# A change to a kernel

A Trainium2 kernel in raw Bass. Each change is traced through the code before it is run; then its result is given, and at the end why.

## The inputs

From the reference program:

~~~python
D_MODEL = 1024
BATCH = 1
SEQ = 2048
DEPTH = 1
HEAD_DIM = 64
N_HEADS_A = 8
N_HEADS_B = 8
WIDTH_A = N_HEADS_A * HEAD_DIM
WIDTH_B = N_HEADS_B * HEAD_DIM
MIX_WIDTH = WIDTH_A + WIDTH_B
IN_SIZES = (WIDTH_A, WIDTH_A, WIDTH_A, WIDTH_B, WIDTH_B, WIDTH_B, MIX_WIDTH)
IN_COLS = sum(IN_SIZES)
DILATED_CONFIGS = ((128, 1), (512, 4), (2048, 16))
BLK = 128
N_BUCKETS = 32
MAX_DISTANCE = 2048
LN_EPS = 1e-5
DEEPNORM_ALPHA = (2.0 * DEPTH) ** 0.25
DEEPNORM_BETA = (8.0 * DEPTH) ** -0.25
kernel_name = "hybrid_dilated_stickbreaking_deepnorm"
_drawn_inputs = setup_inputs
def setup_inputs(seed: int = 0) -> dict:
    key = jax.random.key(seed)
    ks = jax.random.split(key, 10)
    x = jax.random.normal(ks[0], (BATCH, SEQ, D_MODEL), jnp.float32)
    ln0_g = 1.0 + 0.02 * jax.random.normal(ks[1], (D_MODEL,), jnp.float32)
    ln0_b = 0.02 * jax.random.normal(ks[2], (D_MODEL,), jnp.float32)
    col_scale = np.ones((IN_COLS,), np.float32)
    offs = np.concatenate([[0], np.cumsum(IN_SIZES)])
    col_scale[offs[2]:offs[3]] = DEEPNORM_BETA
    col_scale[offs[5]:offs[6]] = DEEPNORM_BETA
    w_in = (jax.random.normal(ks[3], (DEPTH, D_MODEL, IN_COLS), jnp.float32)
            * (D_MODEL ** -0.5) * jnp.asarray(col_scale))
    w_out = (jax.random.normal(ks[4], (DEPTH, MIX_WIDTH, D_MODEL), jnp.float32)
             * (MIX_WIDTH ** -0.5) * DEEPNORM_BETA)
    b_out = 0.02 * jax.random.normal(ks[5], (DEPTH, D_MODEL), jnp.float32)
    ln_g = 1.0 + 0.02 * jax.random.normal(ks[6], (DEPTH, D_MODEL), jnp.float32)
    ln_b = 0.02 * jax.random.normal(ks[7], (DEPTH, D_MODEL), jnp.float32)
    rel_bias = 0.5 * jax.random.normal(ks[8], (N_BUCKETS, N_HEADS_A), jnp.float32)
    return {"x": x, "ln0_g": ln0_g, "ln0_b": ln0_b, "w_in": w_in, "w_out": w_out,
            "b_out": b_out, "ln_g": ln_g, "ln_b": ln_b, "rel_bias": rel_bias}
def setup_inputs(seed=0):
    import zlib
    import numpy as np
    out = dict(_drawn_inputs(seed))
    spreads = {}
    factors = {'ln0_b': 2.73, 'b_out': 3.228, 'ln_g': 2.74, 'ln_b': 2.868, 'rel_bias': 8.0}
    for name, (base, spread) in spreads.items():
        noise = np.random.default_rng([zlib.crc32(name.encode()), seed]).standard_normal(out[name].shape)
        drawn = base * np.exp(spread * noise) if base else spread * noise
        out[name] = __import__('jax').numpy.asarray(drawn.astype(out[name].dtype))
    for name, factor in factors.items():
        out[name] = (out[name] * factor).astype(out[name].dtype)
    return out
~~~

## The kernel

This version passes the check below. Parts that the changes do not touch are left out, as marked.

~~~python
from contextlib import ExitStack
import numpy as np
import concourse.bass as bass
from concourse import mybir
F32 = mybir.dt.float32
F32R = mybir.dt.float32r
ALU = mybir.AluOpType
ACT = mybir.ActivationFunctionType
T = 2048
D = 1024
DH = 64
HEADS = 8
WIDTH = HEADS * DH
IN_COLS = 6 * WIDTH + 2 * WIDTH
GATE_COL = 6 * WIDTH
P = 128
KD = D // P
TB = T // P
CH = 512
NCH = T // CH
QB = CH // P
DILATIONS = (1, 4, 16)
# ... lines 23 to 25 left out
TOE = 3 * P
# ... lines 27 to 31 left out
def at(it, per_turn, n):
    return it * per_turn + n
# ... lines 34 to 67 left out
class Memory:
    def __init__(self, nc, stack):
        self.nc, self.stack = nc, stack
        self.semaphores = []
    def sb(self, name, shape, dtype=F32):
        return self.stack.enter_context(self.nc.sbuf_tensor(name, shape, dtype))
    def ps(self, name, shape=(P, CH)):
        return self.stack.enter_context(self.nc.psum_tensor(name, list(shape), F32))
    def ring(self, name, n, shape, dtype=F32):
        return [self.sb(f"{name}{i}", shape, dtype) for i in range(n)]
    def banks(self, name, n):
        return [self.ps(f"{name}{i}") for i in range(n)]
    def sems(self, name, n):
        return [self.sem(f"{name}{i}") for i in range(n)]
    def sem(self, name):
        self.semaphores.append(self.stack.enter_context(self.nc.semaphore(name)))
        return self.semaphores[-1]
SEGMENTS = (("qk", 3 * WIDTH, 2 * WIDTH, 8), ("vb", 5 * WIDTH, 0, 4), ("va", 2 * WIDTH, 0, 4),
            ("gate", GATE_COL + WIDTH, WIDTH, 4), ("qk", 0, 0, 8), ("gate", GATE_COL, 0, 4))
TILES = [(kind, row + P * j, j) for kind, _, row, tiles in SEGMENTS for j in range(tiles)]
W_TILES = 20
A_TILES = len(TILES) - W_TILES
def front_phase(nc, x, w_tiles, ln_g, ln_b, rel_bias, onehot, toe_d, qk_hi_d, qk_lo_d, gate_d, va_d, dv_d,
                vend_d, wa_d, h_d, ident, mv, rstd, h_hi, h_lo):
    LEAD = 3
    STEPS = NCH * KD
    X_SLOTS, W_SLOTS, ST_SLOTS, ACC_SLOTS, T_SLOTS, V_SLOTS = 8, 3, 2, 4, 2, 2
# ... lines 95 to 112 left out
    with ExitStack() as stack:
# ... lines 114 to 132 left out
        x_loaded = m.sems("x_loaded", X_SLOTS)
# ... lines 134 to 142 left out
        w_first_loaded = m.sems("w_first_loaded", LEAD)
        wa_loaded, wa_stored = m.sems("wa_raw_loaded", A_SLOTS), m.sems("wa_stored", A_SLOTS)
# ... lines 145 to 152 left out
        st_stored = m.sems("st_stored", ST_SLOTS)
# ... lines 154 to 163 left out
        def _(sp):
# ... lines 165 to 169 left out
            def load_w(t):
                if t >= LEAD:
                    sp.wait_ge(w_split, t)
                done = w_first_loaded[t] if t < LEAD else w_loaded
                sp.dma_start(raw_of(t), w_tiles[t]).then_inc(done, 16)
# ... lines 175 to 188 left out
            def store(n):
# ... lines 190 to 193 left out
                done = st_stored[n % ST_SLOTS]
                hi, lo = st[n % ST_SLOTS][:, 0:CH], st[n % ST_SLOTS][:, CH:2 * CH]
                if kind == "qk":
                    sp.dma_start(qk_hi_d[row:row + P, cols], hi).then_inc(done, 16)
                    sp.dma_start(qk_lo_d[row:row + P, cols], lo).then_inc(done, 16)
                elif kind == "gate":
                    sp.dma_start(gate_d[row:row + P, cols], lo).then_inc(done, 16)
                elif kind == "vb":
                    sp.dma_start(dv_d[cols, 2 * j:2 * j + 2, :].rearrange("(b p) h x -> p b (h x)", p=P),
                                 st[n % ST_SLOTS][:].rearrange("p (b y) -> p b y", b=QB)).then_inc(done, 16)
                else:
                    src = st[n % ST_SLOTS][:].rearrange("p (b h x) -> p b h x", b=QB, h=2)
                    for hh in range(2):
                        sp.dma_start(va_d[2 * j + hh, cols, :, :].rearrange("(b p) a d -> p b (a d)", p=P),
                                     src[:, :, hh, :]).then_inc(done, 16)
# ... lines 209 to 254 left out
            for slot in range(ST_SLOTS):
                sp.wait_ge(st_stored[slot], stored_by(len(GROUPS) - ST_SLOTS + slot))
            sp.wait_ge(vend_stored, 16 * 2)
            sp.wait_ge(h_stored, 16 * 4)
            for slot in range(A_SLOTS):
                sp.wait_ge(wa_stored[slot], 32 * A_TILES // A_SLOTS)
        @block.gpsimd
        def _(pool):
# ... lines 263 to 293 left out
        def _(pe):
# ... lines 295 to 366 left out
        def _(act):
# ... lines 368 to 370 left out
            def high_w(t):
# ... lines 372 to 375 left out
                if t >= W_SLOTS:
                    act.wait_ge(proj_done, max(n for n, (u, _) in enumerate(GROUPS) if u == t - W_SLOTS) + 1)
                act.activation(w_hi[w_slot(t)][:], raw_of(t), ACT.Copy).then_inc(w_hi_done, 1)
            def normed(s):
                g, k = divmod(s, KD)
                act.wait_ge(tp_done, s + 1)
                act.activation(tp[s % T_SLOTS][:], tp[s % T_SLOTS][:], ACT.Identity,
                               scale=g_col[:, k:k + 1], bias=b_col[:, k:k + 1]).then_inc(full_done, 1)
                act.wait_ge(full_done, s + 1)
                act.activation(h_hi[g][:, k, :], tp[s % T_SLOTS][:], ACT.Copy).then_inc(hi_done, 1)
            def first(n):
# ... lines 387 to 389 left out
                if kind in ("vb", "va"):
                    v = V_INDEX[n]
                    act.wait_ge(vtp_done, v + 1)
                    dst = st[n % ST_SLOTS][:].bitcast(F32R).rearrange("p (q x) -> p q x", x=2 * DH)
                    src = vtp[v % V_SLOTS][:].rearrange("p (q d) -> p q d", d=DH)
                    act.activation(dst[:, :, 0:DH], src, ACT.Copy).then_inc(first_done, 1)
# ... lines 396 to 424 left out
            for n in range(MAIN, len(GROUPS)):
# ... lines 426 to 443 left out
                if n == VB_LAST + 2:
                    act.wait_ge(vend_tp, 1)
                    act.activation(vend_t[:], tp[0][0:2 * TB, :], ACT.Copy).then_inc(vend_copied, 1)
        @block.vector
        def _(dve):
# ... lines 449 to 469 left out
            def second(n):
                kind = KIND[n]
                dve.wait_ge(first_done, n + 1)
                if kind in ("vb", "va"):
                    v = V_INDEX[n]
                    dst = st[n % ST_SLOTS][:].rearrange("p (q x) -> p q x", x=2 * DH)
                    src = vtp[v % V_SLOTS][:].rearrange("p (q d) -> p q d", d=DH)
# ... lines 477 to 479 left out
                hi, lo = st[n % ST_SLOTS][:, 0:CH], st[n % ST_SLOTS][:, CH:2 * CH]
# ... lines 481 to 485 left out
            def out_of_acc(n):
# ... lines 487 to 491 left out
                if KIND[n] == "va":
# ... lines 493 to 546 left out
                    dve.tensor_tensor(wa_slot(a, 0).bitcast(F32R), wa_slot(a, 0), wa_slot(a, 1),
                                      ALU.subtract).then_inc(wa_split, 1)
        return m.semaphores
class HeadTiles:
    QK_LOADS = 5
    FIRST_LOADS = 2 * QK_LOADS
    def __init__(self, nc, stack, h_hi, h_lo):
# ... lines 554 to 569 stand in the diff
                                     (self.q_hi2, 0, qk_hi_d, q), (self.q_hi2, DH, qk_hi_d, q),
                                     (self.q_lo0, 0, qk_lo_d, q)):
            sp.dma_start(tile[par][half:half + DH, cols].bitcast(F32), src[bass.ds(row, DH), cols]) \
                .then_inc(loaded, 16)
    def load_bias(self, sp, toe_d, head, par):
        for c in range(3):
            flat = toe_d[c, bass.ds(head, 1), :, :].rearrange("o a b -> o (a b)")
            band = flat[:, P - 1:P - 1 + P * (TOE - 1)].rearrange("o (i u) -> (o i) u", u=TOE - 1)
            sp.dma_start(self.bias[par][:, c, :], band[:, 0:2 * P]).then_inc(self.bias_loaded[par], 16)
def stick_phase(nc, spent, heads, a_stored, y_stored, h_hi, h_lo, wa_d, h_d, qk_hi_d, qk_lo_d, gate_d, dv_d, vend_d,
                toe_d, selector, mask, ident, y_d):
    QB_STEPS = NCH * (NCH + 1) // 2 * QB
    UNITS = [(h, g, c) for h in range(HEADS) for g in range(NCH) for c in range(g, -1, -1)]
    STEPS = len(UNITS) * QB
# ... lines 584 to 586 left out
    W_SLOTS, W_IN, Z_SLOTS, T_SLOTS, PART_SLOTS, Q_SLOTS = 12, 4, 2, 2, 4, 3
# ... lines 588 to 590 left out
    FIRST = KD * 3
    H_PIECES = 4
    def keys(n):
# ... lines 594 to 598 left out
    def deal():
        vector = [0.11 + 0.00225 * keys(n) + (0.06 + 0.001 * (CH - P * first_block(n))) for n in range(STEPS)]
        tensor = [0.00091 * keys(n) + 0.00132 * (CH - P * first_block(n)) for n in range(STEPS)]
        low, high = 0.5, 4.0
        for _ in range(50):
# ... lines 604 to 608 left out
        done, out = 0.227 * FIRST, []
        for v, t in zip(vector, tensor):
            done += max(high * v - t, 0.0)
            out.append(min(A_STEPS, int(done / 0.227 + 0.5)))
# ... lines 613 to 617 left out
    def a_group(a):
        kind, row, _ = TILES[W_TILES + a % A_TILES]
# ... lines 620 to 623 left out
    with ExitStack() as stack:
        m = Memory(nc, stack)
        wa_hi = m.ring("wa_hi", 2, [P, KD, P], F32R)
        wa_lo = m.ring("wa_lo", 2, [P, KD, P], F32R)
        st = m.ring("st_a", 2, [P, 2 * CH])
        k_both = m.ring("kb_both", 2, [P, T], F32R)
        q_hi2 = m.ring("qb_hi2", Q_SLOTS, [P, CH], F32R)
        q_lo0 = m.ring("qb_lo0", Q_SLOTS, [P, CH], F32R)
        dv = m.ring("dv", 2, [P, TB, 2 * DH], F32R)
        v_end = m.ring("v_end", 2, [QB, NCH, 2 * DH], F32R)
# ... lines 634 to 645 left out
        k_loaded = [m.sems(f"kb{par}_loaded", NCH) for par in range(2)]
        dv_loaded = [m.sems(f"dv{par}_loaded", NCH) for par in range(2)]
        q_loaded, gate_loaded = m.sems("qb_loaded", Q_SLOTS), m.sems("b_gate_loaded", 2)
        v_end_loaded = m.sems("v_end_loaded", 2)
        sel_loaded, mask_loaded, sel_done = m.sem("sel_loaded"), m.sem("mask_loaded"), m.sem("sel_done")
        zeros_set, q_zeros_set = m.sem("b_zeros_set"), m.sem("b_q_zeros_set")
        wa_loaded, h_loaded = m.sems("wa_loaded", 2), m.sems("h_loaded", 2)
        a_done, a_first, a_second = m.sem("a_done"), m.sem("a_first"), m.sem("a_second")
# ... lines 654 to 659 left out
        def _(sp):
# ... lines 661 to 669 left out
            def load_q(n):
# ... lines 671 to 674 left out
                for dst, src in ((q_hi2[n % Q_SLOTS][0:DH, :], qk_hi_d), (q_hi2[n % Q_SLOTS][DH:P, :], qk_hi_d),
                                 (q_lo0[n % Q_SLOTS][0:DH, :], qk_lo_d)):
                    sp.dma_start(dst.bitcast(F32), src[row:row + DH, cols]).then_inc(q_loaded[n % Q_SLOTS], 16)
# ... lines 678 to 689 left out
            def load_gate(n):
                if n >= 2:
                    sp.wait_ge(y_done, n - 1)
                h, g = divmod(n, NCH)
                sp.dma_start(gate[n % 2][:], gate_d[WIDTH + h * DH:WIDTH + (h + 1) * DH, g * CH:(g + 1) * CH]) \
                    .then_inc(gate_loaded[n % 2], 16)
# ... lines 696 to 711 left out
            def store_a(a):
# ... lines 713 to 715 left out
                hi, lo = st[a % 2][:, 0:CH], st[a % 2][:, CH:2 * CH]
                if kind == "qk":
                    sp.dma_start(qk_hi_d[row:row + P, cols], hi).then_inc(a_stored[a % 2], 16)
                    sp.dma_start(qk_lo_d[row:row + P, cols], lo).then_inc(a_stored[a % 2], 16)
                else:
                    sp.dma_start(gate_d[row:row + P, cols], lo).then_inc(a_stored[a % 2], 16)
            def load_first(upto):
                cols = slice(0, T - CH) if upto < NCH else slice(T - CH, T)
                stored = A_TILES * (upto - 1) + 4
                sp.wait_ge(a_done, A_TILES * (NCH - 1))
                sp.wait_ge(a_stored[stored % 2], a_stored_by(stored))
                heads.load_qk(sp, qk_hi_d, qk_lo_d, 0, 0, heads.first_loaded, cols)
            def load_first_bias():
                heads.load_bias(sp, toe_d, 0, 0)
            later = {}
            def plan(s, what, *args):
                later.setdefault(s, []).append((what, args))
# ... lines 733 to 747 left out
            for n in range(GROUPS):
# ... lines 749 to 751 left out
                if n + 2 < GROUPS:
                    plan(LAST[n] + VALUES_LAG + 4, load_gate, n + 2)
# ... lines 754 to 773 left out
            load_gate(0)
            load_gate(1)
            for s in range(STEPS + VALUES_LAG + 8):
                for what, args in later.get(s, ()):
                    what(*args)
        @block.gpsimd
        def _(pool):
            for semaphore in spent:
                pool.sem_clear(semaphore)
            for slot in range(Q_SLOTS):
                pool.memset(q_lo0[slot][DH:P, :].bitcast(F32), 0.0).then_inc(q_zeros_set, 1)
# ... lines 785 to 791 stand in the diff
        @block.tensor
        def _(pe):
            def scores(n):
                (h, g, c), i = UNITS[n // QB], n % QB
                group = h * NCH + g
                if c == g and i == 0:
                    pe.wait_ge(k_loaded[h % 2][g], 32 * (h // 2 + 1))
# ... lines 799 to 801 left out
                width = keys(n)
                q, k = slice(i * P, (i + 1) * P), slice(c * CH, c * CH + width)
                z = z_ps[n % Z_SLOTS][:, 0:width]
                pe.matmul(z, q_hi2[group % Q_SLOTS][:, q], k_both[h % 2][:, k], start=True, stop=False)
                pe.matmul(z, q_lo0[group % Q_SLOTS][:, q], k_both[h % 2][:, k], start=False, stop=True) \
# ... lines 807 to 817 left out
            def values(n):
# ... lines 819 to 830 left out
                cols = slice(first_block(n) * P, CH)
                pe.wait_ge(lo_done, n + 1)
                pe.matmul(o[:, cols], dv[h % 2][:, c * QB + j, :], WT_hi[n % PART_SLOTS][:, cols],
                          start=False, stop=False)
                pe.matmul(o[:, cols], dv[h % 2][:, c * QB + j, :], WT_lo[n % PART_SLOTS][:, cols],
# ... lines 836 to 864 left out
        def _(act):
# ... lines 866 to 872 left out
            def high_part(n):
                cols = slice(first_block(n) * P, CH)
                act.wait_ge(t_done, n + 1)
                if n >= PART_SLOTS:
                    act.wait_ge(av_done, n - PART_SLOTS + 1)
# ... lines 878 to 884 left out
            def first(a):
                act.wait_ge(a_done, a + 1)
                if a >= 2:
                    act.wait_ge(a_stored[a % 2], a_stored_by(a - 2))
# ... lines 889 to 904 left out
        def _(dve):
# ... lines 906 to 920 left out
            def low_part(n):
                cols = slice(first_block(n) * P, CH)
                dve.wait_ge(hi_done, n + 1)
                if n >= PART_SLOTS:
                    dve.wait_ge(av_done, n - PART_SLOTS + 1)
                dve.tensor_tensor(WT_lo[n % PART_SLOTS][:, cols], t_ps[n % T_SLOTS][:, cols],
                                  WT_hi[n % PART_SLOTS][:, cols].bitcast(F32), ALU.subtract).then_inc(lo_done, 1)
# ... lines 928 to 933 left out
            def second(a):
                dve.wait_ge(a_first, a + 1)
                hi, lo = st[a % 2][:, 0:CH], st[a % 2][:, CH:2 * CH]
                if a_group(a)[0] == "qk":
                    dve.tensor_tensor(lo.bitcast(F32R), acc[a % 2][:], hi, ALU.subtract).then_inc(a_second, 1)
                else:
                    dve.tensor_tensor(lo, acc[a % 2][:], hi, ALU.mult).then_inc(a_second, 1)
            dve.memset(zeros[:], 0.0).then_inc(zeros_set, 1)
            dve.wait_ge(zeros_set, 1)
# ... lines 943 to 945 left out
            for s in range(STEPS + VALUES_LAG + 2):
# ... lines 947 to 953 left out
                if s - VALUES_LAG - 1 in LAST:
                    add_halves(LAST.index(s - VALUES_LAG - 1))
    return [a_stored_by(A_GROUPS - 2 + slot) for slot in range(2)], [16 * GROUPS // 2] * 2
def dilated_phase(nc, heads, a_stored, all_stored, b_stored, all_y_stored, qk_hi_d, qk_lo_d, gate_d, va_d, toe_d, ident, y_d):
    TURN_HEADS = 2
    PAIRS = HEADS // TURN_HEADS
    NTILE = TB
    ORDER = (2, 1, 0)
    def tiles_of(c):
        per = TB // DILATIONS[c]
        return [(r * per + n, r, n) for r in range(DILATIONS[c]) for n in range(per)]
    def make_bunches():
        out = []
        for c in ORDER:
            tiles, size = tiles_of(c), (4 if c == 2 else 2)
            for a in range(0, NTILE, size):
                col, bunch = 0, []
                for idx, r, n in tiles[a:a + size]:
                    nk = 1 if n == 0 else 2
                    bunch.append((c, idx, r, n, nk, col))
                    col += nk * P
                out.append((bunch, col))
        return out
    BUNCHES = make_bunches()
    NB = len(BUNCHES)
    STEPS = TURN_HEADS * NB
    OBANKS = 3 * NTILE // 4
    def bank_of(c, idx):
        return ORDER.index(c) * (NTILE // 4) + idx // 4
    LAG_T, LAG_H, LAG_L, LAG_V, LAG_O = 2, 2, 2, 4, 5
# ... lines 984 to 998 stand in the diff
        o_low = m.ring("oa_low", 2, [P, 4, DH])
        rows = m.ring("rows", 2, [P, 3, NTILE, ROW])
        moved = m.sb("moved", [P, 2, NTILE, ROW])
        neg_m = m.sb("neg_m", [P, NTILE])
        diff = m.sb("diff", [P, 3, NTILE])
        weight = m.sb("weight", [P, 3, NTILE])
        den = m.sb("den", [P, 3, NTILE])
        factor = m.sb("factor", [P, 3, NTILE])
        y_pos = m.sb("y_pos", [P, TB, P])
        term = m.sb("term", [P, TB, DH])
        gate = m.sb("gate_a", [P, T])
        s_ps, t_ps = m.banks("s_ps", 2), m.banks("pt_ps", 2)
# ... lines 1011 to 1017 stand in the diff
        pv_done, low_copied, rows_done = m.sem("pv_done"), m.sem("oa_low_copied"), m.sem("rows_done")
        second_moved, first_moved, rows_back = m.sem("second_moved"), m.sem("first_moved"), m.sem("rows_back")
        sp_passed = m.sem("a_sp_passed")
        passed = m.sem("a_passed")
        small, diff_done, weigh_done = m.sem("small_step"), m.sem("diff_done"), m.sem("weigh_done")
        exp_small = m.sem("exp_small")
        pool_step, merged = m.sem("pool_step"), m.sem("merged")
# ... lines 1025 to 1027 left out
        V_LOADS = (2, 4, 2)
        SMALL = 6
        block = stack.enter_context(nc.Block())
        def run_turns(eng, one_step):
            for s in range(STEPS):
                one_step(0, None, s)
            with eng.Fori(1, PAIRS) as it:
                for s in range(STEPS):
                    one_step(it, it - 1, s)
            for s in range(STEPS, STEPS + max(LAG_O, LAST_WEIGH + 2)):
# ... lines 1038 to 1057 stand in the diff
                    sp.dma_start(y_d[bass.ds(pair * P, P), ch * CH:(ch + 1) * CH],
                                 gate[:, ch * CH:(ch + 1) * CH]).then_inc(y_stored, 16)
# ... lines 1060 to 1068 stand in the diff
                sp.sem_inc(sp_passed, 1)
# ... lines 1070 to 1101 stand in the diff
            pe.sem_inc(pt_done, SCORE_SLOTS)
            pe.sem_inc(pv_done, PART_SLOTS)
            pe.sem_inc(y_done, NCH)
            def scores(it, b):
                par, bunch = b // NB, BUNCHES[b % NB][0]
                if b % NB == 0:
                    first = isinstance(it, int) and it == 0
                    if first:
                        pe.wait_ge(heads.zeros_set, par + 1)
                    if first and par == 0:
# ... lines 1112 to 1131 stand in the diff
                last.then_inc(pt_done, 1)
            def values(it, b):
                par, bunch = b // NB, BUNCHES[b % NB][0]
                pe.wait_ge(lo_done, 2 + at(it, STEPS, b + 1))
# ... lines 1136 to 1148 stand in the diff
            def transpose_pair(pair, last_pair=False):
                pe.wait_ge(merged, 1 + at(pair, 2, 1 if last_pair else 2))
                for ch in range(NCH):
                    if last_pair:
                        pe.wait_ge(last_merged, ch + 1)
                    pe.wait_ge(gated, at(pair, NCH, ch + 1))
                    for j in range(4):
# ... lines 1156 to 1161 left out
                if then := behind(it, before, s, STEPS, LAG_T):
                    transpose_weights(*then)
                if then := behind(it, before, s, STEPS, LAG_V):
                    values(*then)
                if s == PAIR_AT and before is not None:
                    transpose_pair(before)
            run_turns(pe, one_step)
# ... lines 1169 to 1182 stand in the diff
            def high_part(it, b):
                width = BUNCHES[b % NB][1]
                act.wait_ge(pt_done, SCORE_SLOTS + at(it, STEPS, b + 1))
                act.wait_ge(pv_done, at(it, STEPS, b + 1))
                act.activation(PT_hi[b % PART_SLOTS][:, 0:width], t_ps[b % 2][:, 0:width], ACT.Copy).then_inc(hi_done, 1)
            def copy_low(it, par, bank, b):
                n = par * OBANKS + bank
                act.wait_ge(pv_done, PART_SLOTS + at(it, STEPS, b + 1))
                act.wait_ge(rows_done, at(it, 2 * OBANKS, n + 1))
                src = o_ps[n % 2][:].rearrange("p (i a d) -> p i a d", i=4, a=2)
                act.activation(o_low[n % 2][:], src[:, :, 1, :], ACT.Copy).then_inc(low_copied, 1)
# ... lines 1194 to 1196 left out
            def one_step(it, before, s):
                if then := behind(it, before, s, STEPS, LAG_O):
                    turn, b = then
                    for bank in BANKS_AFTER[b % NB]:
                        copy_low(turn, b // NB, bank, b)
# ... lines 1202 to 1205 left out
                if s == WEIGH_AT + NB:
# ... lines 1207 to 1213 left out
        def _(dve):
            dve.sem_inc(min_done, 2)
            dve.sem_inc(lo_done, 2)
            dve.sem_inc(rows_done, 2)
            dve.sem_inc(gated, 2)
            def minima(it, b):
                par, bunch = b // NB, BUNCHES[b % NB][0]
                if b % NB == 0:
                    dve.wait_ge(bias_loaded[par], at(it, 48, 48))
                    if not (isinstance(it, int) and it == 0):
                        dve.wait_ge(merged, 1 + at(it, 2, par - 1))
                dve.wait_ge(s_done, at(it, STEPS, b + 1))
                dve.wait_ge(exp_done, at(it, STEPS, b + 1))
# ... lines 1227 to 1233 stand in the diff
            def low_part(it, b):
                width = BUNCHES[b % NB][1]
                dve.wait_ge(hi_done, at(it, STEPS, b + 1))
                dve.wait_ge(pv_done, at(it, STEPS, b + 1))
                dve.tensor_tensor(PT_lo[b % PART_SLOTS][:, 0:width], t_ps[b % 2][:, 0:width],
                                  PT_hi[b % PART_SLOTS][:, 0:width].bitcast(F32), ALU.subtract).then_inc(lo_done, 1)
            def add_halves(it, par, bank, b):
                n = par * OBANKS + bank
                dve.wait_ge(low_copied, 2 + at(it, 2 * OBANKS, n + 1))
                src = o_ps[n % 2][:].rearrange("p (i a d) -> p i a d", i=4, a=2)
                c, quad = ORDER[bank // 4], bank % 4
                dve.tensor_tensor(rows[par][:, c, 4 * quad:4 * quad + 4, 0:DH], src[:, :, 0, :],
                                  o_low[n % 2][:], ALU.add).then_inc(rows_done, 1)
# ... lines 1247 to 1259 left out
            def weigh_sums(it, par):
# ... lines 1261 to 1268 left out
                dve.tensor_tensor(factor[:], weight[:], den[:, 0, :].unsqueeze(1).broadcast_to([P, 3, NTILE]),
# ... lines 1270 to 1276 left out
            def merge_last(ch):
                tiles = slice(4 * ch, 4 * ch + 4)
                out, part = y_pos[:, tiles, DH:P], term[:, tiles, :]
                if ch == 0:
                    dve.wait_ge(merged, 2 * PAIRS)
                    dve.wait_ge(weigh_done, 2 * PAIRS)
                for c in range(3):
                    src = rows[1][:, 0, tiles, 0:DH] if c == 0 else moved[:, c - 1, tiles, 0:DH]
                    share = factor[:, c, tiles].unsqueeze(2).broadcast_to([P, 4, DH])
                    dve.tensor_tensor(out if c == 0 else part, src, share, ALU.mult).then_inc(last_step, 1)
# ... lines 1287 to 1294 left out
            def one_step(it, before, s):
                if s < STEPS:
                    minima(it, s)
                if then := behind(it, before, s, STEPS, LAG_O):
                    turn, b = then
                    for bank in BANKS_AFTER[b % NB]:
                        add_halves(turn, b // NB, bank, b)
                if then := behind(it, before, s, STEPS, LAG_L):
                    low_part(*then)
                for after, small_sums in ((0, weigh_maxima), (1, weigh_sums)):
                    if s == WEIGH_AT + after + NB:
                        small_sums(it, 0)
                    if s == WEIGH_AT + after and before is not None:
                        small_sums(before, 1)
                    if s == STEPS + LAST_WEIGH + after:
# ... lines 1310 to 1314 left out
            for ch in range(NCH):
                merge_last(ch)
                if ch > 0:
                    apply_gate(PAIRS - 1, ch - 1)
            apply_gate(PAIRS - 1, NCH - 1)
        @block.gpsimd
        def _(pool):
            def merge(it, par):
                h = at(it, 2, par)
                pool.wait_ge(weigh_done, h + 1)
                if par == 0:
                    pool.wait_ge(y_done, at(it, NCH, NCH))
                out = y_pos[:, :, par * DH:(par + 1) * DH]
                for c in range(3):
                    src = rows[par][:, 0, :, 0:DH] if c == 0 else moved[:, c - 1, :, 0:DH]
                    share = factor[:, c, :].unsqueeze(2).broadcast_to([P, TB, DH])
                    if c == 0:
                        pool.tensor_tensor(out, src, share, ALU.mult).then_inc(pool_step, 1)
                    else:
                        pool.tensor_tensor(term[:], src, share, ALU.mult).then_inc(pool_step, 1)
                        pool.wait_ge(pool_step, h * 4 + 2 * c)
                        last = pool.tensor_tensor(out, out, term[:], ALU.add)
                        if c == 1:
                            last.then_inc(pool_step, 1)
# ... lines 1339 to 1349 stand in the diff
    HALVES = D // CH
    RAW = 4
    with ExitStack() as stack:
        m = Memory(nc, stack)
        wo_raw = m.ring("wo_raw", RAW, [P, D])
        wo_hi = m.sb("wo_hi", [P, KD, D], F32R)
        wo_lo = m.sb("wo_lo", [P, KD, D], F32R)
        y_sb = m.ring("y_sb", SLOTS, [P, KD, P])
        y_hi = m.ring("y_hi", SLOTS, [P, KD, P], F32R)
        y_lo = m.ring("y_lo", SLOTS, [P, KD, P], F32R)
        base = m.ring("base", SLOTS, [P, D])
        u = m.ring("u", 2, [P, D])
        res = m.ring("res", 2, [P, D])
        g_res, b_res = m.sb("g_res", [P, D]), m.sb("b_res", [P, D])
        b_out_row = m.sb("b_out_row", [P, D])
        g_row, b_row = m.sb("g_row", [P, D]), m.sb("b_row", [P, D])
        stats = m.ring("stats4_", 2, [P, 12])
        mv = m.ring("mv4_", 2, [P, 2])
        rstd = m.ring("rstd4_", 2, [P, 1])
        neg_half = m.sb("neg_half4", [P, 1])
        acc = m.banks("out_ps", SLOTS * HALVES)
        wo_loaded = m.sems("wo_loaded", RAW)
        y_loaded, x_loaded = m.sems("y4_loaded", SLOTS), m.sems("x4_loaded", SLOTS)
# ... lines 1373 to 1381 left out
        stored = m.sems("out_stored", 2)
        block = stack.enter_context(nc.Block())
        @block.sync
        def _(sp):
# ... lines 1386 to 1409 left out
            for row, src in ((g_res, ln0_g), (b_res, ln0_b), (b_out_row, b_out)):
                sp.dma_start(row[:], src.partition_broadcast(P)).then_inc(res_rows_loaded, 16)
# ... lines 1412 to 1415 left out
            for row, src in ((g_row, ln_g), (b_row, ln_b)):
                sp.dma_start(row[:], src.partition_broadcast(P)).then_inc(out_rows_loaded, 16)
# ... lines 1418 to 1423 left out
            for i in range(2):
                sp.wait_ge(stored[i], 16 * TB // 2)
        @block.gpsimd
        def _(pool):
# ... lines 1428 to 1435 left out
        def _(pe):
# ... lines 1437 to 1457 left out
        def _(act):
# ... lines 1459 to 1480 left out
        def _(dve):
# ... lines 1482 to 1543 left out
def build(nc, x, ln0_g, ln0_b, w_tiles, w_out, b_out, ln_g, ln_b, rel_bias, onehot, selector, mask, out):
    toe_d = nc.dram_tensor("toe_d", [3, HEADS, P, TOE], F32)
    qk_hi_d = nc.dram_tensor("qk_hi_d", [4 * WIDTH, T], F32)
    qk_lo_d = nc.dram_tensor("qk_lo_d", [4 * WIDTH, T], F32)
# ... lines 1548 to 1552 left out
    wa_d = nc.dram_tensor("wa_d", [A_TILES, 2, P, KD, P], F32)
    h_d = nc.dram_tensor("h_d", [2, 2, P, KD, CH], F32)
    with ExitStack() as stack:
# ... lines 1556 to 1558 left out
        with ExitStack() as held:
            h_hi = [held.enter_context(nc.sbuf_tensor("h_hi0", [P, KD, CH], F32R))]
            h_lo = [held.enter_context(nc.sbuf_tensor("h_lo0", [P, KD, CH], F32R))]
            with ExitStack() as mixing:
                h_hi.append(mixing.enter_context(nc.sbuf_tensor("h_hi1", [P, KD, CH], F32R)))
                h_lo.append(mixing.enter_context(nc.sbuf_tensor("h_lo1", [P, KD, CH], F32R)))
# ... lines 1565 to 1569 left out
                heads = HeadTiles(nc, held, h_hi[0], h_lo[0])
                between = Memory(nc, held)
                a_stored, b_stored = between.sems("a_stored", 2), between.sems("b_y_stored", 2)
                all_stored, all_y_stored = stick_phase(nc, spent, heads, a_stored, b_stored, h_hi, h_lo, wa_d, h_d, qk_hi_d,
# ... lines 1574 to 1602 left out
~~~

## The check

Each version is built for the chip and then run in the instruction-level simulator with its race detector on. The run must end, and the outputs must be finite and agree with the reference within bounds. A version can fail by a data race, a semaphore race, a deadlock, NaN or inf, wrong values, a read of memory that it has not written, or a refusal by the build. The simulator fills memory that was never written with NaN and refuses most reads of bytes that still belong to an earlier tile.

## Change 1, to the kernel above

~~~diff
--- before.py
+++ after.py
@@ -554,16 +554,27 @@
         m = Memory(nc, stack)
         hi, lo = h_hi[:].rearrange("p k c -> p (k c)"), h_lo[:].rearrange("p k c -> p (k c)")
         self.k_both, self.q_hi2, self.q_lo0 = [hi[:, 0:T]], [hi[:, T:2 * T]], [lo[:, 0:T]]
-        self.bias = [lo[:, T:T + 6 * P].bitcast(F32).rearrange("p (c u) -> p c u", c=3)]
+        self.bias = [lo[:, T + 6 * P * i:T + 6 * P * (i + 1)].bitcast(F32).rearrange("p (c u) -> p c u", c=3)
+                     for i in range(2)]
         self.qk_loaded, self.bias_loaded = m.sems("a_qk_loaded", 2), m.sems("bias_loaded", 2)
         self.first_loaded, self.zeros_set = m.sem("a_first_loaded"), m.sem("a_q_zeros_set")
-    def add_odd(self, nc, stack):
+    def add_others(self, nc, stack):
         m = Memory(nc, stack)
         for tiles, name in ((self.k_both, "k_both"), (self.q_hi2, "q_hi2"), (self.q_lo0, "q_lo0")):
             tiles.append(m.sb(name, [P, T], F32R)[:])
-        self.bias.append(m.sb("bias", [P, 3, 2 * P])[:])
-    def set_zeros(self, pool, par):
-        pool.memset(self.q_lo0[par][DH:P, :].bitcast(F32), 0.0).then_inc(self.zeros_set, 1)
+        self.k_res = {1: m.sb("k_res4", [P, T], F32R)}
+        self.q_hi_res = {1: m.sb("q_hi_res4", [P, T], F32R), 2: m.sb("q_hi_res16", [P, T], F32R)}
+        self.q_lo_res = {1: m.sb("q_lo_res4", [P, T], F32R), 2: m.sb("q_lo_res16", [P, T], F32R)}
+    def set_zeros(self, pool, q_lo):
+        pool.memset(q_lo[DH:P, :].bitcast(F32), 0.0).then_inc(self.zeros_set, 1)
+    def order(self, pool, c, par, done):
+        pairs = [(self.q_hi_res[c][:], self.q_hi2[par]), (self.q_lo_res[c][:], self.q_lo0[par])]
+        if c == 1:
+            pairs.append((self.k_res[c][:], self.k_both[par]))
+        for dst, src in pairs:
+            last = pool.tensor_copy(dst.rearrange("p (r m) -> p r m", r=DILATIONS[c]),
+                                    src.bitcast(F32).rearrange("p (m r) -> p r m", r=DILATIONS[c]))
+        last.then_inc(done, 1)
     def load_qk(self, sp, qk_hi_d, qk_lo_d, head, par, loaded, cols=slice(0, T)):
         q, k = head * DH, head * DH + WIDTH
         for tile, half, src, row in ((self.k_both, 0, qk_hi_d, k), (self.k_both, DH, qk_lo_d, k),
@@ -785,7 +796,7 @@
             for n in range(GROUPS):
                 if n == FIRST_FREE:
                     pool.wait_ge(a_done, A_TILES * (NCH - 1))
-                    heads.set_zeros(pool, 0)
+                    heads.set_zeros(pool, heads.q_lo0[0])
                 pool.wait_ge(gate_loaded[n % 2], 16 * (n // 2 + 1))
                 pool.wait_ge(sum_done, n + 1)
                 pool.tensor_tensor(y_sum[n % 2][:], y_sum[n % 2][:], gate[n % 2][:], ALU.mult).then_inc(y_done, 1)
@@ -984,15 +995,15 @@
     WEIGH_AT, PAIR_AT = 4, 13
     LAST_WEIGH = 4
     assert WEIGH_AT + 1 >= LAG_O
-    SCORE_SLOTS, PART_SLOTS = 4, 4
+    NEG_SLOTS, SCORE_SLOTS, PART_SLOTS = 2, 4, 4
     BANKS_AFTER = [[bank for bank in range(OBANKS)
                     if bank in [bank_of(t[0], t[1]) for t in bunch if t[1] % 4 == 3]] for bunch, _ in BUNCHES]
     with ExitStack() as stack:
         m = Memory(nc, stack)
-        heads.add_odd(nc, stack)
+        heads.add_others(nc, stack)
         k_both, q_hi2, q_lo0, bias = heads.k_both, heads.q_hi2, heads.q_lo0, heads.bias
-        v = [m.ring(f"va{c}_", 2, [P, TB, 2 * DH], F32R) for c in range(3)]
-        neg_s = m.ring("neg_s", SCORE_SLOTS, [P, CH])
+        v = [m.sb(f"va{c}", [P, TB, 2 * DH], F32R) for c in range(3)]
+        neg_s = m.ring("neg_s", NEG_SLOTS, [P, CH])
         prob = m.ring("prob", SCORE_SLOTS, [P, CH])
         PT_hi = m.ring("PT_hi", PART_SLOTS, [P, CH], F32R)
         PT_lo = m.ring("PT_lo", PART_SLOTS, [P, CH], F32R)
@@ -1011,7 +1022,8 @@
         o_ps, y_ps = m.banks("oa_ps", 2), m.banks("y_ps", 2)
         move_d = [[nc.dram_tensor(f"move{c}{i}_d", [T, ROW], F32) for i in range(2)] for c in (1, 2)]
         qk_loaded, bias_loaded = heads.qk_loaded, heads.bias_loaded
-        v_loaded = [m.sems(f"va{c}_loaded", 2) for c in range(3)]
+        v_loaded = m.sems("va_loaded", 3)
+        ordered, pool_passed = m.sem("a_ordered"), m.sem("a_pool_passed")
         gate_loaded = m.sem("gate_a_loaded")
         s_done, min_done, exp_done = m.sem("s_done"), m.sem("min_done"), m.sem("exp_done")
         pt_done, hi_done, lo_done = m.sem("pt_done"), m.sem("pt_hi_done"), m.sem("pt_lo_done")
@@ -1038,20 +1050,20 @@
                 one_step(PAIRS - 1, None, s)
         @block.sync
         def _(sp):
-            def load_values(head, par):
+            def load_values(head, c):
                 src = va_d[bass.ds(head, 1), :, :, :].rearrange("o t a d -> (o t) (a d)")
-                for r in (0, 8):
-                    sp.dma_start(v[2][par][:, r:r + 8, :].bitcast(F32),
-                                 src.rearrange("(p r) x -> p r x", r=16)[:, r:r + 8, :]) \
-                        .then_inc(v_loaded[2][par], 16)
-                for r in range(4):
-                    sp.dma_start(v[1][par][:, 4 * r:4 * r + 4, :].bitcast(F32),
-                                 src.rearrange("(n p r) x -> r p n x", p=P, r=4)[r]) \
-                        .then_inc(v_loaded[1][par], 16)
-                for p in (0, DH):
-                    sp.dma_start(v[0][par][p:p + DH].bitcast(F32),
-                                 src.rearrange("(n p) x -> p n x", p=P)[p:p + DH]) \
-                        .then_inc(v_loaded[0][par], 16)
+                if c == 2:
+                    for r in (0, 8):
+                        sp.dma_start(v[2][:, r:r + 8, :].bitcast(F32),
+                                     src.rearrange("(p r) x -> p r x", r=16)[:, r:r + 8, :]).then_inc(v_loaded[2], 16)
+                elif c == 1:
+                    for r in range(4):
+                        sp.dma_start(v[1][:, 4 * r:4 * r + 4, :].bitcast(F32),
+                                     src.rearrange("(n p r) x -> r p n x", p=P, r=4)[r]).then_inc(v_loaded[1], 16)
+                else:
+                    for p in (0, DH):
+                        sp.dma_start(v[0][p:p + DH].bitcast(F32),
+                                     src.rearrange("(n p) x -> p n x", p=P)[p:p + DH]).then_inc(v_loaded[0], 16)
             def finish(pair):
                 for ch in range(NCH):
                     sp.wait_ge(gated, 2 + at(pair, NCH, ch + 1))
@@ -1060,9 +1072,18 @@
                 sp.wait_ge(y_stored, at(pair, 16 * NCH, 16 * NCH))
             def load_gate(pair):
                 sp.dma_start(gate[:], gate_d[bass.ds(pair * P, P), :]).then_inc(gate_loaded, 16)
-            def move(it, par):
+            def load_head(it, par):
+                if par == 1:
+                    if not (isinstance(it, int) and it == 0):
+                        sp.wait_ge(min_done, 2 + at(it, STEPS, 0))
+                else:
+                    sp.wait_ge(min_done, 2 + at(it, STEPS, -NB))
+                heads.load_qk(sp, qk_hi_d, qk_lo_d, at(it, 2, par), par, qk_loaded[par])
+                heads.load_bias(sp, toe_d, at(it, 2, par), par)
+            def rows_of(it, par, c):
+                sp.wait_ge(rows_done, 2 + at(it, 2 * OBANKS, par * OBANKS + bank_of(c, NTILE - 1) + 1))
+            def move_second(it, par):
                 h = at(it, 2, par)
-                sp.wait_ge(rows_done, 2 + at(it, 2 * OBANKS, par * OBANKS + bank_of(2, NTILE - 1) + 1))
                 sp.dma_start(move_d[1][par][:, :].rearrange("(p r) x -> p r x", r=DILATIONS[2]),
                              rows[par][:, 2, :, :]).then_inc(second_moved, 16)
                 sp.wait_ge(merged, h + 1)
@@ -1070,32 +1091,51 @@
                 sp.wait_ge(second_moved, h * 16 + 16)
                 sp.dma_start(moved[:, 1, :, :], move_d[1][par][:, :].rearrange("(n p) x -> p n x", p=P)) \
                     .then_inc(rows_back, 16)
-                sp.wait_ge(rows_done, 2 + at(it, 2 * OBANKS, par * OBANKS + bank_of(1, NTILE - 1) + 1))
+            def move_first(it, par):
                 out = move_d[0][par][:, :].rearrange("(n p r) x -> r p n x", p=P, r=DILATIONS[1])
                 for r in range(DILATIONS[1]):
                     sp.dma_start(out[r], rows[par][:, 1, 4 * r:4 * r + 4, :]).then_inc(first_moved, 16)
+            def move_first_back(it, par):
+                h = at(it, 2, par)
                 sp.wait_ge(first_moved, h * (16 * DILATIONS[1]) + 16 * DILATIONS[1])
                 sp.dma_start(moved[:, 0, :, :], move_d[0][par][:, :].rearrange("(n p) x -> p n x", p=P)) \
                     .then_inc(rows_back, 16)
-            load_values(0, 0)
+            def head(it, par, last=False):
+                start = isinstance(it, int) and it == 0 and par == 0
+                after = (it, 1) if par == 0 else (at(it, 1, 1), 0)
+                after_head = at(it, 2, par + 1)
+                if not (start or last):
+                    load_head(*after)
+                if not start:
+                    sp.wait_ge(pv_done, PART_SLOTS + at(it, STEPS, par * NB))
+                    load_values(at(it, 2, par), 0)
+                rows_of(it, par, 2)
+                if not last:
+                    load_values(after_head, 2)
+                move_second(it, par)
+                if par == 0 and not start:
+                    finish(at(it, 1, -1))
+                    load_gate(it)
+                rows_of(it, par, 1)
+                move_first(it, par)
+                if not last:
+                    load_values(after_head, 1)
+                move_first_back(it, par)
+            load_values(0, 2)
             for slot in range(2):
                 sp.wait_ge(a_stored[slot], all_stored[slot])
                 sp.wait_ge(b_stored[slot], all_y_stored[slot])
-            heads.load_qk(sp, qk_hi_d, qk_lo_d, 1, 1, qk_loaded[1])
-            heads.load_bias(sp, toe_d, 1, 1)
-            load_values(1, 1)
+            load_values(0, 1)
+            load_head(0, 1)
+            load_values(0, 0)
             load_gate(0)
-            with sp.Fori(0, PAIRS - 1) as it:
-                for par in range(2):
-                    move(it, par)
-                    sp.wait_ge(rows_done, 2 + at(it, 2 * OBANKS, (par + 1) * OBANKS))
-                    heads.load_qk(sp, qk_hi_d, qk_lo_d, at(it, 2, 2 + par), par, qk_loaded[par])
-                    heads.load_bias(sp, toe_d, at(it, 2, 2 + par), par)
-                    load_values(at(it, 2, 2 + par), par)
-                finish(it)
-                load_gate(at(it, 1, 1))
-            for par in range(2):
-                move(PAIRS - 1, par)
+            head(0, 0)
+            head(0, 1)
+            with sp.Fori(1, PAIRS - 1) as it:
+                head(it, 0)
+                head(it, 1)
+            head(PAIRS - 1, 0)
+            head(PAIRS - 1, 1, last=True)
             finish(PAIRS - 1)
         @block.tensor
         def _(pe):
@@ -1112,20 +1152,28 @@
                         pe.wait_ge(heads.first_loaded, 16 * HeadTiles.FIRST_LOADS)
                     else:
                         pe.wait_ge(qk_loaded[par], at(it, 16 * HeadTiles.QK_LOADS, 16 * HeadTiles.QK_LOADS * par))
+                in_place = isinstance(it, int) and it == 0 and par == 0
+                if bunch[0][1] == 0 and bunch[0][0] > 0 and not in_place:
+                    pe.wait_ge(ordered, at(it, 4, 2 * par - ORDER.index(1) + ORDER.index(bunch[0][0])))
                 pe.wait_ge(min_done, at(it, STEPS, b + 1))
                 for c, idx, r, n, nk, col in bunch:
                     d = DILATIONS[c]
                     q0 = r + d * P * n
                     k0 = r + d * P * (n - nk + 1)
+                    q_hi, q_lo, keys = q_hi2[par], q_lo0[par], k_both[par]
                     q = slice(q0, q0 + d * (P - 1) + 1, d)
                     k = slice(k0, k0 + d * (nk * P - 1) + 1, d)
+                    if c > 0 and not in_place:
+                        q_hi, q_lo, q = heads.q_hi_res[c], heads.q_lo_res[c], slice(idx * P, (idx + 1) * P)
+                    if c == 1 and not in_place:
+                        keys, k = heads.k_res[c], slice((idx - nk + 1) * P, (idx + 1) * P)
                     out = s_ps[b % 2][:, col:col + nk * P]
-                    pe.matmul(out, q_hi2[par][:, q], k_both[par][:, k], start=True, stop=False)
-                    last = pe.matmul(out, q_lo0[par][:, q], k_both[par][:, k], start=False, stop=True)
+                    pe.matmul(out, q_hi[:, q], keys[:, k], start=True, stop=False)
+                    last = pe.matmul(out, q_lo[:, q], keys[:, k], start=False, stop=True)
                 last.then_inc(s_done, 1)
             def transpose_weights(it, b):
                 width = BUNCHES[b % NB][1]
-                pe.wait_ge(exp_done, SCORE_SLOTS + at(it, STEPS, b + 1))
+                pe.wait_ge(exp_done, NEG_SLOTS + at(it, STEPS, b + 1))
                 pe.wait_ge(lo_done, at(it, STEPS, b + 1))
                 for col in range(0, width, P):
                     last = pe.transpose(t_ps[b % 2][:, col:col + P], prob[b % SCORE_SLOTS][:, col:col + P], ident[:])
@@ -1136,13 +1184,13 @@
                 for c, idx, r, n, nk, col in bunch:
                     bank = par * OBANKS + bank_of(c, idx)
                     if idx == 0:
-                        pe.wait_ge(v_loaded[c][par], at(it, 16 * V_LOADS[c], 16 * V_LOADS[c]))
+                        pe.wait_ge(v_loaded[c], at(it, 32 * V_LOADS[c], 16 * V_LOADS[c] * (par + 1)))
                     if idx % 4 == 0:
                         pe.wait_ge(rows_done, at(it, 2 * OBANKS, bank + 1))
                     out = o_ps[bank % 2][:, (idx % 4) * P:(idx % 4 + 1) * P]
                     for kb in range(nk):
                         w = slice(col + kb * P, col + (kb + 1) * P)
-                        vk = v[c][par][:, idx - nk + 1 + kb, :]
+                        vk = v[c][:, idx - nk + 1 + kb, :]
                         pe.matmul(out, PT_hi[b % PART_SLOTS][:, w], vk, start=(kb == 0), stop=False)
                         last = pe.matmul(out, PT_lo[b % PART_SLOTS][:, w], vk, start=False, stop=(kb == nk - 1))
                 last.then_inc(pv_done, 1)
@@ -1169,14 +1217,14 @@
             transpose_pair(PAIRS - 1, last_pair=True)
         @block.scalar
         def _(act):
-            act.sem_inc(exp_done, SCORE_SLOTS)
+            act.sem_inc(exp_done, NEG_SLOTS)
             act.sem_inc(low_copied, 2)
             def weights(it, b):
                 par, bunch = b // NB, BUNCHES[b % NB][0]
                 act.wait_ge(min_done, 2 + at(it, STEPS, b + 1))
                 act.wait_ge(pt_done, at(it, STEPS, b + 1))
                 for c, idx, r, n, nk, col in bunch:
-                    last = act.activation(prob[b % SCORE_SLOTS][:, col:col + nk * P], neg_s[b % SCORE_SLOTS][:, col:col + nk * P],
+                    last = act.activation(prob[b % SCORE_SLOTS][:, col:col + nk * P], neg_s[b % NEG_SLOTS][:, col:col + nk * P],
                                           ACT.Exp, scale=-1.0, bias=rows[par][:, c, idx, DH:DH + 1],
                                           accum_out=rows[par][:, c, idx, DH + 1:DH + 2])
                 last.then_inc(exp_done, 1)
@@ -1227,7 +1275,7 @@
                 dve.sem_inc(passed, 1)
                 for c, idx, r, n, nk, col in bunch:
                     last = dve.tensor_tensor_reduce(
-                        out=neg_s[b % SCORE_SLOTS][:, col:col + nk * P], in0=s_ps[b % 2][:, col:col + nk * P],
+                        out=neg_s[b % NEG_SLOTS][:, col:col + nk * P], in0=s_ps[b % 2][:, col:col + nk * P],
                         in1=bias[par][:, c, (2 - nk) * P:2 * P], scale=-SCALE, scalar=3e38,
                         op0=ALU.add, op1=ALU.min, accum_out=rows[par][:, c, idx, DH:DH + 1])
                 last.then_inc(min_done, 1)
@@ -1339,11 +1387,30 @@
                             pool.wait_ge(pool_step, h * 4 + 3)
                         else:
                             last.then_inc(merged, 1)
+            def order(it, par):
+                turn, other = (it, 0) if par == 1 else (at(it, 1, -1), 1)
+                pool.wait_ge(qk_loaded[par], at(it, 16 * HeadTiles.QK_LOADS, 16 * HeadTiles.QK_LOADS * par))
+                for c in ORDER[:2]:
+                    through = max(n for n in range(NB) if BUNCHES[n][0][0][0] == c) + 1
+                    pool.wait_ge(s_done, at(turn, STEPS, other * NB + through))
+                    pool.sem_inc(pool_passed, 1)
+                    heads.order(pool, c, par, ordered)
             pool.sem_inc(merged, 1)
-            heads.set_zeros(pool, 1)
-            with pool.Fori(0, PAIRS - 1) as it:
+            for slot in range(2):
+                pool.wait_ge(a_stored[slot], all_stored[slot])
+                pool.wait_ge(b_stored[slot], all_y_stored[slot])
+            heads.set_zeros(pool, heads.q_lo0[1])
+            pool.wait_ge(heads.zeros_set, 2)
+            order(0, 1)
+            merge(0, 0)
+            order(1, 0)
+            with pool.Fori(1, PAIRS - 1) as it:
+                merge(it - 1, 1)
+                order(it, 1)
                 merge(it, 0)
-                merge(it, 1)
+                order(at(it, 1, 1), 0)
+            merge(PAIRS - 2, 1)
+            order(PAIRS - 1, 1)
             merge(PAIRS - 1, 0)
 def output_phase(nc, x, mv_all, rstd_all, y_d, w_out, ln0_g, ln0_b, b_out, ln_g, ln_b, out):
     SLOTS = 4
~~~

### Trace

1. Hunks in order.
 - `HeadTiles`: `bias` becomes two views of `lo`; `add_odd` becomes `add_others`, which adds `k_res`, `q_hi_res`, `q_lo_res`; `set_zeros` takes a tile; `order` is new.
 - Stick phase: the `set_zeros` argument.
 - Dilated setup: `NEG_SLOTS = 2`, `v` has one buffer per configuration, `neg_s` has 2 slots, `v_loaded` is three semaphores, `ordered` and `pool_passed` are new.
 - SP: `load_values` per configuration; `move` is split; `head` replaces the loop.
 - PE: waits on `ordered`, reads the reordered copies, new `v_loaded` counts.
 - ACT and DVE: `neg_s` index and the `exp_done` offset.
 - Pool: waits for the stick stores, then `order` interleaved with `merge`.

2. Bias views. `h_lo[0]` holds 8*512 = 4096 elements a partition. The views are 2048..2816 and 2816..3584, inside the tile and clear of `q_lo0[0]` at 0..2048. `load_head(0, 1)` writes the second one in the dilated block, after stick's use of `h_lo`.

3. Space. Added: five 8 KiB copies, +40960. Removed: the bias, 3072, three `v` buffers, 24576, two `neg_s` slots, 4096. The net is +9216 bytes. Is there room? Dilated tiles come to 65536 + 24576 + 4096 + 8192 + 8192 + 8192 + 2048 for copies, v, neg_s, prob, PT and o_low. With `ROW` taken as 66 (its line is left out), rows and moved add 25344 + 8448, the small tiles 832, and y_pos, term, gate 20480: 175936. The held `h` tiles add 32768, giving 208704; ident, mv and rstd are under 1 KiB. About 208 KiB, 212992 bytes, is usable by the Trainium skill's page on SBUF. It fits by about 3.5 KB on that value of `ROW`.

4. `order` layout. `(m r) -> r m` puts query r + d*m at column r*(T/d) + m. Tile idx = r*per + n starts at r*T/d + n*P = idx*P, matching `slice(idx * P, (idx + 1) * P)`. Keys for c = 1 take (idx-nk+1)*P onward, in the same residue because nk = 1 at n = 0. For c = 2 keys stay strided in `k_both`. The copies cover 128 partitions, so the zero half of `q_lo_res` is copied too; `pool.wait_ge(heads.zeros_set, 2)` comes first. Pool reads and writes SBUF only, a legal `tensor_copy`, and the result is declared F32R.

5. `ordered` counts. The PE wait is 4*it + 2*par - 1 + ORDER.index(c). Head (0,1): 1 for c = 2, 2 for c = 1. Head (1,0): 3, 4. Head (3,1): 13, 14. Pool calls `order` for (0,1), (1,0), (1,1), (2,0), (2,1), (3,0), (3,1): seven times two = 14. Only the last copy of a group increments; each Q7 core takes instructions in order and completion needs all eight cores, so the earlier copies are covered.

6. Could a new `order` overwrite copies still being read? Order (1,0) waits for `s_done` at 0 + 20 + 4 = 24 before c = 2 and 32 before c = 1. With 4, 8 and 8 bunches those are the ends of head 1's c = 2 and c = 1 scores. The c = 0 bunches read `q_hi2[par]`, not the copies. Closed by `pool.wait_ge(s_done, ...)`.

7. Could SP overwrite a source that Pool still reads? `load_head(1, 0)` waits min_done 2+40-20 = 22, all of head 0, which is never reordered. `load_head(1, 1)` waits 42: head 1's minima follow its scores, which follow `ordered` 2, after both groups of copies. `load_head(2, 0)` waits 2+80-20 = 62, after head 2. The bias readers are the same minima. The `qk_loaded` waits are 80*it for par 0 and 80*(it+1) for par 1; no following load starts before the waiting reader has passed.

8. Single `v`. v[2] for the next head loads after `rows_of(it, par, 2)`: bank 3 is added, so all its matmuls have finished. v[1] follows bank 7. v[0] follows pv_done >= 4 + 20*head, all earlier heads' values. PE waits 16*V_LOADS[c]*(head+1): 32, 64 for c = 0 at heads 0, 1. One load per head and configuration: the initial three, then `head` issues 2 and 1 for the next and 0 for its own. No increment of a later load can fill an earlier wait.

9. `neg_s` with 2 slots. The offset is 2, so minima(b) waits for exponentials through b-2, the previous user of slot b%2. Transposition waits 2+b+1, so exponential b is done. `prob` keeps 4 slots under `pt_done` offset 4. Does this tighten into a cycle? minima(s) needs ACT's step s-2, which needs min s-2 and transposes through s-4. Neither leads forward. Further `exp_done` waits in unprinted lines cannot be judged.

10. SP and Pool order. Head (0,0): rows, v[2] for head 1, `move_second` (merged >= 1, the initial increment), first move. Head (0,1): needs min_done 22, pv 24; `move_second` needs merged 2, from merge(0,0). Pool runs order(0,1), at s_done 4 and 12, then merge(0,0) after its weigh near step 24, then order(1,0) before PE's step 40. No cycle.

11. Middle turn. SP in head (1,0) loads head 3's qk, waits pv 44, then rows of c = 2, then merged 3 from merge(0,1), whose weigh falls at step 4 or 5. Then `finish(0)` waits for gating after PE's step 13. While SP is held there, does anything before that gating need it? v[1] and v[0] of head 2 are already issued, and order(1,1) has its qk loads. Pool's merge(1,0) waits y_done from that same transpose, and order(1,1) goes before it with s_done 44 and 52. All can advance.

12. Last turn. Pool does merge(2,1), order(3,1), merge(3,0); DVE does the last merge. SP loads (3,1) in head (3,0) and skips the next head's loads by `last=True`; `finish(3)` closes. Finishing counts run pairs 0, 1, 2 inside heads and 3 after. DRAM staging is reused two heads later, after an SP wait on merged has covered the earlier read back.

13. Addresses moved. `load_values(0, 2)` is issued before the waits on `a_stored` and `b_stored`, as are DVE's first writes to `neg_s` and `rows`. Could they meet a stick store still reading? The stick layout in the left-out lines decides `y_sum`, so this stays open. Pool's memset of `q_lo0[1]` is behind the new waits, and its copies are behind `qk_loaded[1]`, issued after them.

14. Forecast. No fault follows from the printed lines. The riskiest new access is Pool's rewrite of the shared copies while PE runs, closed by the `s_done` waits and by `ordered`. What remains is the tight space and the placement before the store waits. A pass is expected.

Verdict before the run: it passes the check (chance of passing: 77 in 100).

### Result

The version passed the check. It also gave the right result on a Trainium2 chip.

## Why change 1 passed

A near version failed with a data race:

~~~text
RaceCondition: Single-core race (core 0)
WRITE(q_lo_res4) without proper synchronization with prior op READ(st_a0) that updates a_stored0 to 640, but this WRITE only waited on a_stored0 >= 624. The prior op is SDMA packets on HWDGE queue of SP (qSPDynamicHW) engines 0,1,2,3,4,5,6,7,8,9,10,11,12,13,14,15 (#677 on engine 0).
Prior Instruction I-4734 :  SP DMACopy wait:S[a_second]>=47 out=[dt.float32@gate_d_set+525824:[[2048, 128], [1, 512]]] in=[dt.float32@st_a0_set+512:[[1024, 128], [1, 512]]] queue=qSPDynamicHW mode=Copy oob_is_err=True cce_op=AluOpType.bypass single_packet=False ant_dge_precooked=True  update:S[a_stored0]+=16
[cut]
~~~

From that version to this one:

~~~diff
--- before.py
+++ after.py
@@ -569,5 +569,5 @@
         pool.memset(q_lo[DH:P, :].bitcast(F32), 0.0).then_inc(self.zeros_set, 1)
     def order(self, pool, c, par, done):
-        pairs = [(self.q_hi_res[c][:], self.q_hi2[par]), (self.q_lo_res[c][0:DH], self.q_lo0[par][0:DH])]
+        pairs = [(self.q_hi_res[c][:], self.q_hi2[par]), (self.q_lo_res[c][:], self.q_lo0[par])]
         if c == 1:
             pairs.append((self.k_res[c][:], self.k_both[par]))
@@ -1148,5 +1148,5 @@
                     first = isinstance(it, int) and it == 0
                     if first:
-                        pe.wait_ge(heads.zeros_set, 1 if par == 0 else 4)
+                        pe.wait_ge(heads.zeros_set, par + 1)
                     if first and par == 0:
                         pe.wait_ge(heads.first_loaded, 16 * HeadTiles.FIRST_LOADS)
@@ -1397,6 +1397,9 @@
                     heads.order(pool, c, par, ordered)
             pool.sem_inc(merged, 1)
-            for q_lo in (heads.q_lo_res[2], heads.q_lo_res[1], heads.q_lo0[1]):
-                heads.set_zeros(pool, q_lo)
+            for slot in range(2):
+                pool.wait_ge(a_stored[slot], all_stored[slot])
+                pool.wait_ge(b_stored[slot], all_y_stored[slot])
+            heads.set_zeros(pool, heads.q_lo0[1])
+            pool.wait_ge(heads.zeros_set, 2)
             order(0, 1)
             merge(0, 0)
~~~

The easiest place to break is a Pool write at the start of the dilated phase into SBUF that the stick phase's last stores may still be reading. Nothing in the Pool stream waits for those stores unless a line says so.

The near version shows this. Its Pool stream went straight to `heads.set_zeros(pool, q_lo)` over `heads.q_lo_res[2]`, `heads.q_lo_res[1]` and `heads.q_lo0[1]`. The message names a WRITE of `q_lo_res4` against the SP store I-4734 still reading `st_a0`. That store takes `a_stored0` to 640, and the write had waited only for 624, one increment of 16 short.

The passing version waits first, with `pool.wait_ge(a_stored[slot], all_stored[slot])` and the matching `b_stored` wait. It memsets only `q_lo0[1]`. `order` now copies the whole of `q_lo0[par]`, zero half included, so `q_lo_res4` is first written behind `qk_loaded[1]`, whose loads SP issues after the same waits.

`pool.wait_ge(heads.zeros_set, 2)` also matters. The memset starts at partition 64 and the copy at 0, so different Q7 cores serve partitions 64 to 127. By the Trainium skill's GPSIMD page, Pool order alone does not order them. The ordering rule for the stores comes from the message.

The trace in hindsight. The forecast was right. Step 13 decided it, with "Pool's memset of `q_lo0[1]` is behind the new waits, and its copies are behind `qk_loaded[1]`", but gave it one sentence. Step 14 instead named the rewrite of the copies, closed by `s_done`, as the riskiest access; that closure holds (24 and 32 recounted).

Recounted: growth 9216 bytes, total 208704, `ordered` 1 to 14, waits 22, 42 and 62.

Step 3 rested on an assumed `ROW` of 66, and step 13 on unprinted stick layout. The build settles that the space fits. The clean simulator run settles, for the simulator, the early `load_values(0, 2)` and DVE's first writes.

To carry over. When a change gives an engine an early write into tiles allocated after an earlier phase's tiles are released, check that the write comes after the full final count of the earlier phase's DMA stores that may still read those bytes, by the engine's own wait or by a wait on something issued after that count. If Pool then copies what it memset from another start partition, look for a semaphore wait between the two.
